# A change to a kernel

A Trainium2 kernel in raw Bass for eight cores. Each change is traced through the code before it is run; then its result is given, and at the end why.

## The inputs

From the reference program:

~~~python
D_MODEL = 1024
BATCH = 8
SEQ = 2048
DEPTH = 2
CHUNK = 64
N_MEM = 256
EPS = 1e-6
N_SUBLAYER_NORMS = 6
GDN_HEADS = 4
GDN_DK = 128
GDN_DV = 128
GDN_QK = GDN_HEADS * GDN_DK
GDN_VW = GDN_HEADS * GDN_DV
GDN_QKV = 2 * GDN_QK + GDN_VW
CONV_W = 4
MLA_HEADS = 4
MLA_Q_RANK = 256
MLA_KV_RANK = 256
MLA_NOPE = 128
MLA_ROPE = 64
MLA_V = 128
MLA_VW = MLA_HEADS * MLA_V
MLA_SCALE = (MLA_NOPE + MLA_ROPE) ** -0.5
ROPE_BASE = 10000.0
Q_BLOCK = 128
E_SECTIONS = (GDN_QKV, GDN_VW, GDN_HEADS, GDN_HEADS, MLA_Q_RANK, MLA_KV_RANK, MLA_ROPE)
E_IN = GDN_QKV + GDN_VW + 2 * GDN_HEADS + MLA_Q_RANK + MLA_KV_RANK + MLA_ROPE
E_MIX = GDN_VW + MLA_VW
LRU_WIDTH = D_MODEL
LRU_BLOCKS = 4
LRU_BW = LRU_WIDTH // LRU_BLOCKS
LRU_C = 8.0
XA_HEADS = 4
XA_HD = D_MODEL // XA_HEADS
D_FF = ((8 * D_MODEL + 3 * 256 - 1) // (3 * 256)) * 256
N_EVEN = (DEPTH + 1) // 2
N_ODD = DEPTH // 2
def setup_inputs(seed: int = 0) -> dict:
    key = jax.random.key(seed)
    ks = list(jax.random.split(key, 40))
    f32 = jnp.float32
    def nrm(shape, fan_in):
        return jax.random.normal(ks.pop(), shape, f32) * (fan_in ** -0.5)
    def gain(shape):
        return 1.0 + 0.05 * jax.random.normal(ks.pop(), shape, f32)
    def small(shape):
        return 0.01 * jax.random.normal(ks.pop(), shape, f32)
    x = jax.random.normal(ks.pop(), (BATCH, SEQ, D_MODEL), f32)
    mem = jax.random.normal(ks.pop(), (BATCH, N_MEM, D_MODEL), f32)
    offset = jax.random.randint(ks.pop(), (BATCH, 1), 0, 64, dtype=jnp.int32) * CHUNK
    positions = (offset + jnp.arange(SEQ, dtype=jnp.int32)[None, :]).astype(jnp.int32)
    e_a_log = jnp.log(jax.random.uniform(ks.pop(), (N_EVEN, GDN_HEADS), f32, 1.0, 16.0))
    dt = jnp.exp(jax.random.uniform(ks.pop(), (N_EVEN, GDN_HEADS), f32,
                                    math.log(1e-3), math.log(1e-1)))
    e_dt_bias = dt + jnp.log(-jnp.expm1(-dt))
    a0 = jax.random.uniform(ks.pop(), (N_ODD, LRU_WIDTH), f32, 0.9, 0.999)
    o_a_param = jnp.log(a0) - jnp.log1p(-a0)
    return {
        "x": x,
        "mem": mem,
        "positions": positions,
        "norm_gains": gain((DEPTH, N_SUBLAYER_NORMS, D_MODEL)),
        "mem_norm": gain((D_MODEL,)),
        "e_w_in": nrm((N_EVEN, D_MODEL, E_IN), D_MODEL),
        "e_conv_w": nrm((N_EVEN, CONV_W, GDN_QKV), CONV_W),
        "e_a_log": e_a_log,
        "e_dt_bias": e_dt_bias,
        "e_o_norm": gain((N_EVEN, GDN_DV)),
        "e_q_norm": gain((N_EVEN, MLA_Q_RANK)),
        "e_kv_norm": gain((N_EVEN, MLA_KV_RANK)),
        "e_w_uq": nrm((N_EVEN, MLA_Q_RANK, MLA_HEADS * (MLA_NOPE + MLA_ROPE)), MLA_Q_RANK),
        "e_w_ukv": nrm((N_EVEN, MLA_KV_RANK, MLA_HEADS * (MLA_NOPE + MLA_V)), MLA_KV_RANK),
        "e_w_out": nrm((N_EVEN, E_MIX, D_MODEL), E_MIX),
        "o_w_in": nrm((N_ODD, D_MODEL, 2 * LRU_WIDTH), D_MODEL),
        "o_conv_w": nrm((N_ODD, CONV_W, LRU_WIDTH), CONV_W),
        "o_conv_b": small((N_ODD, LRU_WIDTH)),
        "o_gate_a_w": nrm((N_ODD, LRU_BLOCKS, LRU_BW, LRU_BW), LRU_BW),
        "o_gate_a_b": small((N_ODD, LRU_WIDTH)),
        "o_gate_x_w": nrm((N_ODD, LRU_BLOCKS, LRU_BW, LRU_BW), LRU_BW),
        "o_gate_x_b": small((N_ODD, LRU_WIDTH)),
        "o_a_param": o_a_param,
        "o_w_out": nrm((N_ODD, LRU_WIDTH, D_MODEL), LRU_WIDTH),
        "xa_wq": nrm((DEPTH, D_MODEL, D_MODEL), D_MODEL),
        "xa_wkv": nrm((DEPTH, D_MODEL, 2 * D_MODEL), D_MODEL),
        "xa_wo": nrm((DEPTH, D_MODEL, D_MODEL), D_MODEL),
        "ffn_w_in": nrm((DEPTH, D_MODEL, 2 * D_FF), D_MODEL),
        "ffn_w_out": nrm((DEPTH, D_FF, D_MODEL), D_FF),
    }
~~~

## The kernel

This version passes the check below. Parts that the changes do not touch are left out, as marked.

~~~python
import numpy as np
import ml_dtypes
import concourse.bass as bass
import concourse.mybir as mybir
from concourse.bass_utils import run_bass_kernel_spmd
F32 = mybir.dt.float32
BF16 = mybir.dt.bfloat16
I32 = mybir.dt.int32
AF = mybir.ActivationFunctionType
ALU = mybir.AluOpType
AX = mybir.AxisListType
SIZE = {F32: 4, BF16: 2, I32: 4}
T = 2048
D = 1024
# ... lines 15 to 19 left out
SB_LO = 16512
# ... lines 21 to 24 left out
        self.sem = sem
# ... lines 26 to 28 left out
    def up(self, *event, by=1):
        self.n += by
        self.counts[event] = self.n
        return by
    def at(self, *event):
        return 1 if self.known is None else self.known[event]
# ... lines 35 to 46 left out
class Map:
    def __init__(self, nc, lo=SB_LO, hi=SB_HI, tag=""):
        self.nc = nc
        self.top = lo
        self.hi = hi
        self.tag = tag
        self.n = 0
    def tile(self, name, shape, dtype, parts=128):
        size = SIZE[dtype]
        for s in shape:
            size *= s
        off = (self.top + 63) // 64 * 64
        assert off + size <= self.hi, "SBUF is full at " + name
        self.top = off + size
        self.n += 1
        t = self.nc.alloc_sbuf_tensor_at("%s_%s%d" % (name, self.tag, self.n), [parts] + list(shape), dtype, offset=off)
        return t[tuple(slice(None) for _ in range(len(shape) + 1))]
# ... lines 64 to 80 left out
def lay_out(nc, plan):
    k = K()
    k.nc = nc
    k.S = Sems(nc, plan)
# ... lines 85 to 89 left out
    k.ps = nc.alloc_psum_tensor("ps", [128, 4096], F32)
# ... lines 91 to 104 left out
    k.ones_bf = m.tile("ones_bf", (128,), BF16)
# ... lines 106 to 113 left out
    core = m.top
# ... lines 115 to 123 left out
    mx = Map(nc, SB_LO, SB_LO + 65536, "f")
    k.hT = mx.tile("hT", (8, T), BF16)
    k.xs = [mx.tile("xs", (D,), F32) for _ in range(8)]
    mx = Map(nc, SB_LO + 32768, SB_LO + 65536, "w")
# ... lines 128 to 142 left out
    mx = Map(nc, SB_LO, SB_LO + 65536, "x")
    k.g_all, k.lnb, k.beta_all, k.gc_all, k.egc, k.egl, k.edec, k.bg, k.lrq, k.lrk, k.r1, k.col = [
        mx.tile(name, (16, 4), F32) for name in ("g_all", "lnb", "beta_all", "gc_all", "egc", "egl", "edec", "bg",
                                                 "lrq", "lrk", "r1", "col")]
    k.lr = mx.tile("lr", (16, 8), F32)
    k.alog = mx.tile("alog", (4,), F32)
    k.dtb = mx.tile("dtb", (4,), F32)
    k.on_col = mx.tile("on_col", (1,), F32)
    k.triu = mx.tile("triu", (128,), F32)
    k.ones_f = mx.tile("ones_f", (128,), F32)
    k.ident_f = mx.tile("ident_f", (128,), F32)
    k.maskA = mx.tile("maskA", (128,), F32)
    k.maskS = mx.tile("maskS", (128,), F32)
    k.same01 = mx.tile("same01", (128,), BF16)
    k.off01 = mx.tile("off01", (128,), BF16)
    k.ssn, k.rsn, k.mhalf = [mx.tile(name, (4,), F32) for name in ("ssn", "rsn", "mhalf")]
    k.gbT = k.junk.bitcast(F32)[0:64, 0:256].rearrange("p (w t) -> p w t", t=128)
    k.sqo, k.dtS = [k.gain[:, 512 * j:512 * j + 512].rearrange("p (h d) -> p h d", d=128) for j in range(2)]
    k.dtA = mx.tile("dtA", h4, F32)
    k.gR = [mx.tile("gR", (2, 4, 128), F32) for _ in range(3)]
    k.S_f = mx.tile("S_f", h4, F32)
    k.egcR = mx.tile("egcR", h4, F32)
    k.decA, k.decAb = [[mx.tile(name, h4, F32) for _ in range(2)] for name in ("decA", "decAb")]
    k.S_b, k.vnew, k.outa = [mx.tile(name, h4, BF16) for name in ("S_b", "vnew", "outa")]
    k.aqkT, k.kdec, k.vb = [
# ... lines 168 to 184 stand in the diff
    k.o1, k.o2 = [mx.tile("o", (T,), BF16) for _ in range(2)]
    m.top = mix
    k.PTm = [m.tile("PTm", (512,), BF16) for _ in range(8)]
    k.rec = m.tile("rec", (512,), F32)
    m.top = cossin
    k.e_wout = m.tile("e_wout", (8, D), BF16)
    m.top = mix + 10752
    k.e_tmp = [m.tile("tmp", (D,), F32)]
    m.top = core
    k.e_tmp.append(m.tile("tmp", (D,), F32))
    m.top = base
# ... lines 196 to 203 left out
    k.PT = [m.tile("PT", (8, 128), BF16) for _ in range(2)]
    k.mx = [m.tile("mx", (4,), F32) for _ in range(2)]
# ... lines 206 to 208 left out
    low = m.top
    assert m.top <= SB_HI // 64 * 64 - 4 * 16384
    m.top = SB_HI // 64 * 64 - 4 * 16384
# ... lines 212 to 217 left out
    for at in (mix, base + 57344 + 1024):
        m.top = at
        k.mem_nT.append(m.tile("mem_nT", (8, 256), BF16))
        k.kT.append(m.tile("kT", (8, 256), BF16))
    m.top = base
# ... lines 223 to 231 left out
    k.f_tmp.append(m.tile("tmp", (D,), F32))
    k.sgate = [k.f_tmp[0][:, 0:512], k.f_tmp[0][:, 512:1024]]
    m.top = base
# ... lines 235 to 253 left out
    m.top = lru
    k.o_tmp = [m.tile("tmp", (D,), F32) for _ in range(2)]
    return k
def bank(k, b, n=1):
    return k.ps[:, b * 512:(b + n) * 512]
# ... lines 259 to 266 left out
def stage_end(k, eng, who, st):
    eng.drain().then_inc(k.S("stage_end").sem, k.S("stage_end").up(who, st))
def stage_begin(k, eng, st):
    i = STAGES.index(st)
    if i > 0:
        eng.wait_ge(k.S("stage_end").sem, 5 * i)
def act_norm_sums(k, st, tiles):
    act, S = k.nc.scalar, k.S
# ... lines 275 to 282 left out
def act_norm_rstd(k, st, tiles):
    act, S = k.nc.scalar, k.S
# ... lines 285 to 288 left out
    act.activation(out=k.rs[:, a:b], in_=k.ss[:, a:b], func=AF.Ln, bias=float(D * EPS)).then_inc(
        r.sem, r.up(st, a, "ln"))
    act.wait_ge(r.sem, r.n)
    act.activation(out=k.rs[:, a:b], in_=k.rs[:, a:b], func=AF.Exp, scale=-0.5).then_inc(r.sem, r.up(st, a))
def act_norm_hT(k, st, tiles, hT, col0, banks):
    act, S = k.nc.scalar, k.S
# ... lines 295 to 300 left out
    dve, S = k.nc.vector, k.S
# ... lines 302 to 320 left out
    pe, S = k.nc.tensor, k.S
# ... lines 322 to 331 left out
def sp_gain(k, st, row):
    S = k.S
    k.nc.sync.dma_start(out=k.gain, in_=row.partition_broadcast(128)).then_inc(S("gain_in").sem, S("gain_in").up(st, by=16))
def dve_gain(k, st):
    S = k.S
# ... lines 337 to 339 left out
def act_post(k, st, t, py):
    act, S = k.nc.scalar, k.S
# ... lines 342 to 350 left out
    act.activation(out=k.rs2[:, t:t + 1], in_=k.ss2[:, t:t + 1], func=AF.Ln, bias=float(D * EPS)).then_inc(
        q.sem, q.up(st, t, "ln"))
    act.wait_ge(q.sem, q.n)
    act.activation(out=k.rs2[:, t:t + 1], in_=k.rs2[:, t:t + 1], func=AF.Exp, scale=-0.5).then_inc(
        r.sem, r.up(st, t))
def dve_post(k, st, i, t, py, tmp, tiles):
    dve, S = k.nc.vector, k.S
# ... lines 358 to 362 left out
def pool_post(k, st, i, t, tmp):
    pool, S = k.nc.gpsimd, k.S
    pool.wait_ge(S("dve_post").sem, S("dve_post").at(st, t))
    pool.tensor_tensor(out=k.x[:, t, :], in0=k.x[:, t, :], in1=tmp[i % 2], op=ALU.add).then_inc(
        S("pool_x").sem, S("pool_x").up(st, t))
def pe_out(k, st, src, wout, base):
    pe, S = k.nc.tensor, k.S
# ... lines 370 to 375 left out
        py = bank(k, base + 2 * (i % 2), 2)
# ... lines 377 to 383 left out
    pe, S = k.nc.tensor, k.S
# ... lines 385 to 389 left out
def act_out(k, st, base):
    act, S, l = k.nc.scalar, k.S, int(st[-1])
    a, sq, q = S("xa_act"), S("act_sumsq"), S("act_post_sq")
    for t in range(18):
        if t < 16:
            act_post(k, st, t, bank(k, base + 2 * (t % 2), 2))
        if t == 2:
# ... lines 397 to 403 left out
            act.activation(out=k.rsm, in_=k.ssm, func=AF.Ln, bias=float(D * EPS)).then_inc(a.sem, a.up(l, "memln"))
            act.wait_ge(a.sem, a.n)
            act.activation(out=k.rsm, in_=k.rsm, func=AF.Exp, scale=-0.5).then_inc(a.sem, a.up(l, "memrs"))
# ... lines 407 to 414 left out
    act, S = k.nc.scalar, k.S
# ... lines 416 to 429 left out
    dve, S = k.nc.vector, k.S
# ... lines 431 to 448 left out
def sp_front(k):
    sp, S, d = k.nc.sync, k.S, k.dram
    xv = d["x"].rearrange("(t p) d -> p t d", p=128)
    for t in range(16):
        if t == 1:
            sp_gain(k, "mla", d["norm_gains"][0, 0, :])
            sp.dma_start(out=k.ident, in_=d["ident_bf"]).then_inc(S("ident_in").sem, S("ident_in").up(by=16))
        if t == 3:
            sp.dma_start(out=k.posi, in_=d["positions"].partition_broadcast(128)).then_inc(
                S("pos_in").sem, S("pos_in").up("pos", by=16))
            sp.dma_start(out=k.invf, in_=d["inv_freq"]).then_inc(S("pos_in").sem, S("pos_in").up("all", by=16))
        if t == 6:
            for name, dst in (("ones_bf", k.ones_bf), ("rank_cols", k.rank_cols), ("conv_cols", k.conv_cols),
                              ("kmask_bf", k.ka[64:AUG, :])):
                sp.dma_start(out=dst, in_=d[name]).then_inc(
                    S("consts").sem, S("consts").up("all" if name == "kmask_bf" else name, by=16))
# ... lines 465 to 467 left out
        sp.dma_start(out=k.xs[t % 8], in_=xv[:, t, :]).then_inc(s.sem, s.up(t, by=16))
    stage_end(k, sp, "sp", "front")
def pool_front(k):
    pool, S, d = k.nc.gpsimd, k.S, k.dram
    w_in = d["e_w_in"][0].rearrange("(kc kp) n -> kp kc n", kp=128)
    g = S("front_pool")
    for name, dst, c0, c1 in (("wlat", k.wlat, 2056, 2568), ("wkr", k.wkr, 2568, 2632), ("wz", k.wz, 1536, 2048),
                              ("wab", k.wab, 2048, 2056)):
        pool.dma_start(out=dst, in_=w_in[:, :, c0:c1]).then_inc(S(name + "_in").sem, S(name + "_in").up(by=16))
# ... lines 477 to 481 left out
    for hf in range(2):
# ... lines 483 to 490 left out
        for c in range(12):
# ... lines 492 to 496 left out
            if hf == 0 and c == 8:
                pool.wait_ge(S("dve_h").sem, S("dve_h").at("front", 9))
                pool.dma_start(out=k.wz1, in_=w_in[:, :, 1536:2048]).then_inc(S("wz1_in").sem, S("wz1_in").up(by=16))
# ... lines 500 to 502 left out
def pool_group_load(k, n):
    pool, S = k.nc.gpsimd, k.S
# ... lines 505 to 508 left out
    pool.dma_start(out=k.wsl[n % 6], in_=k.dram["e_w_in"][0].rearrange("(kc kp) n -> kp kc n", kp=128)[
        :, :, c * 128:(c + 1) * 128]).then_inc(s.sem, s.up(n, by=16))
def pool_front_rstd(k, t):
    pool, S = k.nc.gpsimd, k.S
# ... lines 513 to 515 left out
    pool.tensor_scalar(out=col, in0=k.ss[:, t:t + 1], scalar1=float(D * EPS), scalar2=None, op0=ALU.add).then_inc(
# ... lines 517 to 520 left out
    pool, S = k.nc.gpsimd, k.S
# ... lines 522 to 530 left out
    pe, S = k.nc.tensor, k.S
# ... lines 532 to 589 left out
    pe, S = k.nc.tensor, k.S
# ... lines 591 to 605 left out
    pe, S = k.nc.tensor, k.S
# ... lines 607 to 618 left out
    pe, S = k.nc.tensor, k.S
# ... lines 620 to 630 left out
    pe, S = k.nc.tensor, k.S
# ... lines 632 to 646 left out
def pe_sums(k, hf, c):
    pe, S = k.nc.tensor, k.S
# ... lines 649 to 656 left out
    act, S = k.nc.scalar, k.S
# ... lines 658 to 690 left out
    act, S = k.nc.scalar, k.S
# ... lines 692 to 695 left out
    act, S = k.nc.scalar, k.S
# ... lines 697 to 703 left out
    act, S = k.nc.scalar, k.S
# ... lines 705 to 709 left out
    act, S = k.nc.scalar, k.S
# ... lines 711 to 717 left out
    act, S = k.nc.scalar, k.S
# ... lines 719 to 724 left out
            r.sem, r.up(tb, j, "ln"))
# ... lines 726 to 728 left out
    act, S = k.nc.scalar, k.S
# ... lines 730 to 732 left out
        before = (hf, c - 3) if c >= 3 else (0, 9 + c)
# ... lines 734 to 737 left out
    act, S = k.nc.scalar, k.S
# ... lines 739 to 745 left out
    dve, S = k.nc.vector, k.S
# ... lines 747 to 770 left out
    dve, S = k.nc.vector, k.S
# ... lines 772 to 778 left out
    dve, S = k.nc.vector, k.S
# ... lines 780 to 806 left out
    dve, S = k.nc.vector, k.S
# ... lines 808 to 828 left out
    dve, S = k.nc.vector, k.S
# ... lines 830 to 870 left out
    pe, S = k.nc.tensor, k.S
# ... lines 872 to 917 left out
    pe, S = k.nc.tensor, k.S
# ... lines 919 to 930 left out
    pe, S = k.nc.tensor, k.S
# ... lines 932 to 934 left out
    pe, S = k.nc.tensor, k.S
# ... lines 936 to 958 left out
    pe, S = k.nc.tensor, k.S
# ... lines 960 to 967 left out
    pe, S = k.nc.tensor, k.S
# ... lines 969 to 973 left out
    pe, S = k.nc.tensor, k.S
# ... lines 975 to 977 left out
    pe, S = k.nc.tensor, k.S
# ... lines 979 to 981 left out
        pe.wait_ge(a.sem, a.at(i - 1, "S"))
# ... lines 983 to 991 left out
    pe, S = k.nc.tensor, k.S
# ... lines 993 to 1003 left out
    pe, S = k.nc.tensor, k.S
    pe.wait_ge(S("gdn_dve").sem, S("gdn_dve").at(i, "outa"))
    turns(pe, bf4(k, 7, 0), k.outa, k.ident).then_inc(S("gdn_pe").sem, S("gdn_pe").up(i, "outT"))
def act_gdn(k):
    act, S = k.nc.scalar, k.S
# ... lines 1009 to 1012 left out
    act.activation(out=k.alog, in_=k.alog, func=AF.Exp).then_inc(a.sem, a.up("alog"))
    act.activation(out=k.lnb, in_=k.abraw[:, :, 4:8], func=AF.Exp, scale=-1.0).then_inc(a.sem, a.up("e-b"))
    act.activation(out=k.lr, in_=k.ssq, func=AF.Ln, bias=EPS).then_inc(a.sem, a.up("lr"))
    act.wait_ge(a.sem, a.at("e-b"))
    act.activation(out=k.lnb, in_=k.lnb, func=AF.Ln, bias=1.0).then_inc(a.sem, a.up("lnb"))
    act.wait_ge(v.sem, v.at("dt"))
    act.activation(out=k.g_all, in_=k.g_all, func=AF.Exp).then_inc(a.sem, a.up("ge"))
    act.wait_ge(a.sem, a.n)
    act.activation(out=k.g_all, in_=k.g_all, func=AF.Ln, bias=1.0).then_inc(a.sem, a.up("gl"))
    act.activation(out=k.beta_all, in_=k.lnb, func=AF.Exp, scale=-1.0).then_inc(a.sem, a.up("beta"))
    act.wait_ge(e.sem, e.at("sums"))
    act.activation(out=flat(k.egc), in_=bank(k, 6)[:, 0:64], func=AF.Exp).then_inc(a.sem, a.up("egc"))
    act.activation(out=flat(k.egl), in_=bank(k, 6)[:, 64:128], func=AF.Exp).then_inc(a.sem, a.up("egl"))
    act.wait_ge(v.sem, v.at("edec0"))
    act.activation(out=flat(k.edec), in_=flat(k.edec), func=AF.Exp).then_inc(a.sem, a.up("edec"))
    act.wait_ge(v.sem, v.at("bg0"))
    act.activation(out=flat(k.bg), in_=flat(k.bg), func=AF.Exp).then_inc(a.sem, a.up("bg"))
# ... lines 1030 to 1032 left out
def act_gdn_round(k, p):
    act, S = k.nc.scalar, k.S
# ... lines 1035 to 1053 left out
        act.wait_ge(v.sem, v.at(r, "S"))
        act.copy(out=k.S_b, in_=k.S_f).then_inc(a.sem, a.up(r, "S"))
# ... lines 1056 to 1068 left out
    if there(j):
# ... lines 1070 to 1072 left out
        act.activation(out=k.egcR, in_=k.gR[j % 3][:, 0, :, :], func=AF.Exp).then_inc(a.sem, a.up(j, "egcR"))
        act.wait_ge(e.sem, e.at(j, "W"))
        act.activation(out=k.wT[j % 2], in_=b4(k, chain(k, j)), func=AF.Copy, scale=-1.0).then_inc(
            a.sem, a.up(j, "W"))
    if there(r):
# ... lines 1078 to 1081 left out
        act.activation(out=k.mixT[:, 0:4, blk], in_=bf4(k, 7, 0), func=AF.Copy, scale=k.on_col[:, 0:1]).then_inc(
# ... lines 1083 to 1087 left out
    act, S = k.nc.scalar, k.S
# ... lines 1089 to 1100 left out
    act, S = k.nc.scalar, k.S
# ... lines 1102 to 1104 left out
    act, S = k.nc.scalar, k.S
# ... lines 1106 to 1111 left out
def dve_gdn(k):
    dve, S = k.nc.vector, k.S
# ... lines 1114 to 1120 left out
    dve.tensor_tensor(out=k.g_all, in0=k.abraw[:, :, 0:4], in1=k.dtb.unsqueeze(1).to_broadcast([128, 16, 4]),
                      op=ALU.add).then_inc(v.sem, v.up("dt"))
# ... lines 1123 to 1128 left out
    dve.tensor_scalar(out=k.lrq, in0=k.lr[:, :, 0:4], scalar1=-0.5, scalar2=-0.5 * float(np.log(128.0)), op0=ALU.mult,
                      op1=ALU.add).then_inc(v.sem, v.up("lrq"))
# ... lines 1131 to 1148 left out
    dve.tensor_tensor(out=k.bg, in0=k.r1, in1=k.gc_all, op=ALU.add).then_inc(v.sem, v.up("bg0"))
    dve.wait_ge(v.sem, v.at("edec1"))
    dve.tensor_tensor(out=k.edec, in0=k.edec, in1=k.lrk, op=ALU.add).then_inc(v.sem, v.up("edec0"))
# ... lines 1152 to 1156 left out
def dve_gdn_round(k, p):
    dve, S = k.nc.vector, k.S
# ... lines 1159 to 1193 left out
    if there(r):
        dve.wait_ge(e.sem, e.at(r, "dS"))
        dve.wait_ge(a.sem, a.at(r - 1, "S") if r else a.at("egl"))
# ... lines 1197 to 1199 left out
        ins.then_inc(v.sem, v.up(r, "S"))
# ... lines 1201 to 1203 left out
        dve.tensor_reduce(out=k.ssn, in_=k.sqo, axis=AX.X, op=ALU.add).then_inc(v.sem, v.up(r, "ssn"))
# ... lines 1205 to 1222 left out
def dve_Y(k, i, j):
    dve, S = k.nc.vector, k.S
# ... lines 1225 to 1228 left out
        dve.wait_ge(g.sem, g.at(i, "Y0"))
    else:
        dve.wait_ge(v.sem, v.at(i, "Y", j - 1))
    dve.tensor_tensor(out=Y[(j + 1) % 2], in0=b4(k, chain(k, i) + 2), in1=Y[j % 2], op=ALU.add).then_inc(
        v.sem, v.up(i, "Y", j))
# ... lines 1234 to 1239 stand in the diff
    for p in range(-1, 18):
        pool_gdn_round(k, p)
    stage_end(k, pool, "pool", "gdn")
def pool_gdn_round(k, p):
    pool, S = k.nc.gpsimd, k.S
# ... lines 1245 to 1255 left out
    if there(n):
        gR = k.gR[n % 3]
        pool.wait_ge(S("gR%d_in" % (n % 3)).sem, S("gR%d_in" % (n % 3)).at(n))
        for w, dt, mask, what in ((1, k.dtS, k.maskS, "dtS"), (0, k.dtA, k.maskA, "dtA")):
            if n:
                pool.wait_ge(a.sem, a.at(n - 1, "decAb" if w else "decA"))
            pool.tensor_tensor(out=dt, in0=gR[:, w], in1=bc_h(mask), op=ALU.add).then_inc(g.sem, g.up(n, what))
# ... lines 1263 to 1266 left out
    if there(r):
# ... lines 1268 to 1270 left out
        pool.tensor_scalar(out=k.rsn, in0=k.ssn, scalar1=1.0 / 128, scalar2=EPS, op0=ALU.mult, op1=ALU.add).then_inc(
# ... lines 1272 to 1281 left out
def sp_gdn(k):
    sp, S = k.nc.sync, k.S
# ... lines 1284 to 1286 left out
    for t, src in ((k.alog, d["e_a_log"][0]), (k.dtb, d["e_dt_bias"][0])):
        sp.dma_start(out=t, in_=src.partition_broadcast(128)).then_inc(
            S("gdn_consts").sem, S("gdn_consts").up("gates", by=16))
    for name, t in (("triu_f32", k.triu), ("ones_f32", k.ones_f), ("maskA_f32", k.maskA), ("maskS_f32", k.maskS),
                    ("ident_f32", k.ident_f), ("same01_bf", k.same01), ("off01_bf", k.off01)):
        sp.dma_start(out=t, in_=d[name]).then_inc(S("gdn_consts2").sem, S("gdn_consts2").up(name, by=16))
    sp.dma_start(out=k.on_col, in_=d["e_o_norm"][0].rearrange("(p o) -> p o", o=1)).then_inc(
        S("gdn_consts2").sem, S("gdn_consts2").up("all", by=16))
    sp.wait_ge(S("gdn_dve").sem, S("gdn_dve").at("gbT"))
    for w in range(2):
        sp.dma_start(out=k.gates[w], in_=k.gbT[:, w, :]).then_inc(S("gates_out").sem, S("gates_out").up(w, by=16))
    sp.wait_ge(S("gates_out").sem, 32)
    for i in range(16):
# ... lines 1300 to 1303 left out
        for w in range(2):
            sp.dma_start(out=k.gR[n][:, w, :, :], in_=k.gates[w, 4 * i:4 * i + 4, :].partition_broadcast(128)).then_inc(
                S("gR%d_in" % n).sem, S("gR%d_in" % n).up(i if w else (i, 0), by=16))
    stage_end(k, sp, "sp", "gdn")
AUG = 82
UNITS_A = [(h, g) for h in range(4) for g in range(4)]
def tops(u):
    g = UNITS_A[u][1]
    out = []
    for j in range(4):
        nk = (4 * g + j + 1) * 128
        out.append((j, 0, 0, min(nk, 1024)))
        if nk > 1024:
            out.append((j, 1, 1024, nk))
    return out
def turn(u, what):
    n = sum(len(tops(w)) + 1 for w in range(u))
# ... lines 1321 to 1330 left out
def share(u, kb):
    if u + 1 >= 16:
        return [], False
    steps = 4 * UNITS_A[u][1] + 4
    n = len(tops(u + 1))
    lo, hi = [min(n, x * n // (steps - 2)) for x in (kb, kb + 1)]
    return list(range(lo, hi)), kb == steps - 2
def nth(u, kb):
    return sum(4 * UNITS_A[w][1] + 4 for w in range(u)) + kb
def step_of(n):
    u = 0
    while n >= 4 * UNITS_A[u][1] + 4:
# ... lines 1343 to 1348 stand in the diff
    for h in range(4):
        sp.dma_start(out=k.qa[h][64:AUG, :], in_=d["qmask_bf"]).then_inc(S("qmask_in").sem, S("qmask_in").up(h, by=16))
    sp.wait_ge(S("pool_qrope").sem, S("pool_qrope").at(3, 1))
    r = S("qrope_in")
    for h in range(4):
        for j, o in enumerate((k.o1, k.o2)):
            sp.dma_start(out=k.qa[h][32 * j:32 * j + 32, :], in_=o[32 * h:32 * h + 32, :]).then_inc(
                r.sem, r.up(h, j, by=16))
# ... lines 1357 to 1372 stand in the diff
        pool.wait_ge(S("dve_qrope").sem, S("dve_qrope").at(tb, 1))
        pool.tensor_tensor(out=k.o1[:, tbs], in0=k.rot[0], in1=k.rot[1], op=ALU.subtract).then_inc(q.sem, q.up(tb, 0))
        pool.wait_ge(S("dve_qrope").sem, S("dve_qrope").at(tb, 3))
        pool.tensor_tensor(out=k.o2[:, tbs], in0=k.rot[2], in1=k.rot[3], op=ALU.add).then_inc(q.sem, q.up(tb, 1))
    w_o = d["e_w_out"][0].rearrange("(kc kp) n -> kp kc n", kp=128)
# ... lines 1378 to 1383 stand in the diff
    what, h, tb = PROJ[n]
    return (k.S("dve_v") if what == "v" else k.S("act_qk")), PROJ[n]
def pe_mla(k):
    pe, S = k.nc.tensor, k.S
    stage_begin(k, pe, "mla")
    pe.wait_ge(S("wu_in").sem, S("wu_in").at("ukv"))
    for tb in range(4):
# ... lines 1391 to 1393 left out
        for j in range(2):
            c0 = 512 + 128 * j
            mm(pe, bank(k, 2 * (tb % 2) + j), [(k.wuq[:, kc, c0:c0 + 128], k.c_qnT[:, kc, tbs]) for kc in range(2)]
               ).then_inc(S("pe_qrope").sem, S("pe_qrope").up(tb, j))
    for n, (what, h, tb) in enumerate(PROJ):
# ... lines 1399 to 1403 left out
        if what == "q":
            ins = mm(pe, pb, [(k.wuq[:, kc, h * 128:(h + 1) * 128], k.c_qnT[:, kc, tbs]) for kc in range(2)])
        elif what == "k":
            ins = mm(pe, pb, [(k.wukv[:, kc, h * 128:(h + 1) * 128], k.c_kvnT[:, kc, tbs]) for kc in range(2)])
        else:
            t = tb * 4 + h
            ins = mm(pe, pb, [(k.c_kvnT[:, kc, t * 128:(t + 1) * 128], k.wukv[:, kc, 512:1024]) for kc in range(2)])
        ins.then_inc(S("pe_proj").sem, S("pe_proj").up(what, h, tb))
    pe.wait_ge(S("act_qk").sem, S("act_qk").at("k", 3, 3))
    pe.wait_ge(S("dve_v").sem, S("dve_v").at("v", 3, 3))
    pe.wait_ge(S("qrope_in").sem, S("qrope_in").at(3, 1))
    pe.wait_ge(S("qmask_in").sem, S("qmask_in").at(3))
# ... lines 1416 to 1434 stand in the diff
        w, prior = turn_before(n)
        s = k.S("dve_top")
        k.nc.tensor.wait_ge(s.sem, s.at(w, prior))
def pe_top(k, u, what):
    pe, S = k.nc.tensor, k.S
    h, g = UNITS_A[u]
    j, _, c0, c1 = tops(u)[what]
# ... lines 1442 to 1444 left out
    for c in range(c0, c1, 512):
        ce = min(c + 512, c1)
        ins = mm(pe, out[:, c - c0:ce - c0], [(k.qn[h][:, blk], k.kn[h][:, c:ce]),
# ... lines 1448 to 1450 left out
    pe, S = k.nc.tensor, k.S
# ... lines 1452 to 1457 left out
def group_cols(u, kb):
    g = UNITS_A[u][1]
    q0 = max(0, kb - 4 * g) * 128
    return q0, slice(g * 512 + q0, (g + 1) * 512)
# ... lines 1462 to 1474 stand in the diff
def pe_pv(k, u, kb):
    pe, S = k.nc.tensor, k.S
    h, g = UNITS_A[u]
# ... lines 1478 to 1490 stand in the diff
    for what, h, tb in PROJ:
        if what == "v":
            continue
        act.wait_ge(S("pe_proj").sem, S("pe_proj").at(what, h, tb))
# ... lines 1495 to 1522 stand in the diff
    stage_begin(k, dve, "mla")
    dve.memset(k.mz, 0.0).then_inc(S("dve_neg").sem, S("dve_neg").up("zero"))
    q = S("dve_qrope")
    for tb in range(4):
# ... lines 1527 to 1531 left out
        for j, (x, table) in enumerate(((x1, k.cos), (x2, k.sin), (x1, k.sin), (x2, k.cos))):
            dve.tensor_tensor(out=k.rot[j], in0=x, in1=table[:, tbs], op=ALU.mult).then_inc(q.sem, q.up(tb, j))
    for n, (what, h, tb) in enumerate(PROJ):
        if what == "v":
            dve.wait_ge(S("pe_proj").sem, S("pe_proj").at(what, h, tb))
            dve.tensor_copy(out=k.Vm[:, tb * 4 + h, :], in_=bank(k, 4 + n % 4)).then_inc(
                S("dve_v").sem, S("dve_v").up(what, h, tb))
    for what in range(len(tops(0))):
        dve_top(k, 0, what)
    dve_row(k, 0)
    for u in range(16):
        for kb in range(4 * UNITS_A[u][1] + 4):
            tiles, row = share(u, kb)
            for what in tiles:
# ... lines 1546 to 1552 stand in the diff
    j, place, c0, c1 = tops(u)[what]
    dve.wait_ge(S("pe_top").sem, S("pe_top").at(u, what))
    if what == 0 and u:
        dve.wait_ge(S("dve_neg").sem, S("dve_neg").at(u - 1))
    dve.tensor_reduce(out=k.tops[:, place, j:j + 1], in_=bank(k, top_bank(u, what), 2)[:, 0:c1 - c0], axis=AX.X,
                      op=ALU.max).then_inc(S("dve_top").sem, S("dve_top").up(u, what))
def dve_row(k, u):
    dve, S = k.nc.vector, k.S
    h, g = UNITS_A[u]
# ... lines 1562 to 1575 left out
                             op1=ALU.subtract).then_inc(m.sem, m.up(u))
    dve.wait_ge(S("pe_top").sem, S("pe_top").at(u, -1))
    dve.tensor_copy(out=k.qa[h][64:66, g * 512:(g + 1) * 512], in_=bank(k, top_bank(u, -1))[64:66, :]).then_inc(
        t.sem, t.up(u, -1))
def dve_norm_out(k, u):
    dve, S = k.nc.vector, k.S
# ... lines 1582 to 1588 stand in the diff
    kv = d["xa_wkv"][l].rearrange("(kc kp) n -> kp kc n", kp=128)
    for name, t, src in (("xwk", k.xwk, kv[:, :, 0:D]),
                         ("xwqT", k.xwqT, d["xa_wqT"][l].rearrange("(c p) n -> p c n", p=128)),
                         ("xwv", k.xwv, kv[:, :, D:2 * D])):
        s = S(name + "_in")
        pool.dma_start(out=t, in_=src).then_inc(s.sem, s.up(l, by=16))
def pool_xa_last_weight(k, l):
    pool, S, d = k.nc.gpsimd, k.S, k.dram
    pool.wait_ge(S("xa_pe").sem, S("xa_pe").at(l, "memT", 1))
    pool.dma_start(out=k.xwo, in_=d["xa_wo"][l].rearrange("(c p) n -> p c n", p=128)).then_inc(
        S("xwo_in").sem, S("xwo_in").up(l, by=16))
def pool_xa(k, l):
    pool, S, d = k.nc.gpsimd, k.S, k.dram
    st = "xa%d" % l
    g = S("pool_post")
    for t in range(16):
        col = k.rs2[:, t:t + 1]
        pool.wait_ge(S("act_post_sq").sem, S("act_post_sq").at(st, t))
        pool.tensor_scalar(out=col, in0=k.ss2[:, t:t + 1], scalar1=float(D * EPS), scalar2=None, op0=ALU.add).then_inc(
# ... lines 1608 to 1612 left out
        if t == 2:
# ... lines 1614 to 1616 left out
            pool.dma_start(out=k.wout1, in_=d["ffn_w_out"][l].rearrange("(fc fp) n -> fp fc n", fp=128)[:, 0:11, :]
                           ).then_inc(S("wout1_in").sem, S("wout1_in").up(l, by=16))
# ... lines 1619 to 1622 left out
def sp_xa(k, l):
    sp, S, d = k.nc.sync, k.S, k.dram
# ... lines 1625 to 1628 left out
    sp.dma_start(out=k.gain2, in_=d["norm_gains"][l, 3, :].partition_broadcast(128)).then_inc(
        S("gain2_in").sem, S("gain2_in").up(l, by=16))
    sp.wait_ge(S("pe_y").sem, S("pe_y").at(st, 0))
    sp.dma_start(out=k.gain3, in_=d["norm_gains"][l, 4, :].partition_broadcast(128)).then_inc(
        S("gain3_in").sem, S("gain3_in").up(l, by=16))
    stage_end(k, sp, "sp", "out%d" % l)
def pe_xa(k, l):
    pe, S = k.nc.tensor, k.S
# ... lines 1637 to 1643 left out
    for kc in range(8):
# ... lines 1645 to 1680 left out
    pe, S = k.nc.tensor, k.S
# ... lines 1682 to 1692 left out
    pe, S = k.nc.tensor, k.S
# ... lines 1694 to 1706 left out
    pe, S = k.nc.tensor, k.S
# ... lines 1708 to 1717 left out
def pe_xa_PT(k, l, t):
    pe, S = k.nc.tensor, k.S
    a, v, e = S("xa_act"), S("xa_dve"), S("xa_pe")
    pe.wait_ge(v.sem, v.at(l, "P", t))
    if t:
        pe.wait_ge(a.sem, a.at(l, "PT", t - 1))
# ... lines 1724 to 1726 left out
    ins.then_inc(e.sem, e.up(l, "PT", t))
def pe_xa_out(k, l, t):
    pe, S = k.nc.tensor, k.S
    st = "xa%d" % l
    a, v = S("xa_act"), S("xa_dve")
    pe.wait_ge(a.sem, a.at(l, "PT", t))
# ... lines 1733 to 1737 left out
    py = bank(k, 4 + 2 * (t % 2), 2)
# ... lines 1739 to 1742 left out
def act_xa(k, l):
    act, S = k.nc.scalar, k.S
# ... lines 1745 to 1748 left out
    act.activation(out=k.rs, in_=k.ss, func=AF.Ln, bias=float(D * EPS)).then_inc(rs.sem, rs.up(("xa", l), "ln"))
    act.wait_ge(rs.sem, rs.n)
    act.activation(out=k.rs, in_=k.rs, func=AF.Exp, scale=-0.5).then_inc(rs.sem, rs.up(("xa", l), 0))
    act_memory(k, l, "kT", k.kT[l])
    for kc in (0, 2, 4, 6):
# ... lines 1754 to 1760 left out
    for n in range(17):
        if 8 <= n < 16:
            act_ffn_hT(k, l, n - 8, 0)
        if n >= 1:
            t = n - 1
            act.wait_ge(e.sem, e.at(l, "PT", t))
            if t >= 2:
                act.wait_ge(S("pe_y").sem, S("pe_y").at(st, t - 2))
            act.copy(out=k.PT[t % 2], in_=bank_bf(k, 1).rearrange("p (c t) -> p c t", t=128)).then_inc(
                a.sem, a.up(l, "PT", t))
# ... lines 1771 to 1786 left out
    act, S = k.nc.scalar, k.S
# ... lines 1788 to 1792 left out
    act, S = k.nc.scalar, k.S
# ... lines 1794 to 1798 left out
def act_xa_exp(k, l, t):
    act, S = k.nc.scalar, k.S
# ... lines 1801 to 1803 left out
    if t >= 2:
        act.wait_ge(e.sem, e.at(l, "PT", t - 2))
# ... lines 1806 to 1809 left out
def dve_xa(k, l):
    dve, S = k.nc.vector, k.S
    st = "xa%d" % l
    e, a, v, h = S("xa_pe"), S("xa_act"), S("xa_dve"), S("dve_h")
    scale = 256.0 ** -0.5
# ... lines 1815 to 1823 left out
    for kc in (1, 3, 5, 7):
# ... lines 1825 to 1830 left out
    for n in range(17):
        if n < 16:
            p = n % 2
            dve.wait_ge(e.sem, e.at(l, "S", n))
            if n >= 2:
                dve.wait_ge(a.sem, a.at(l, "exp", n - 2))
            dve.tensor_reduce(out=k.mx[p], in_=bank(k, 2, 2).rearrange("p (h m) -> p h m", m=256), axis=AX.X,
                              op=ALU.max).then_inc(v.sem, v.up(l, "mx", n))
            dve.wait_ge(v.sem, v.n)
            dve.tensor_scalar(out=k.nmx[p], in0=k.mx[p], scalar1=-scale, scalar2=None, op0=ALU.mult).then_inc(
# ... lines 1841 to 1865 left out
    dve, S = k.nc.vector, k.S
# ... lines 1867 to 1871 left out
    dve, S = k.nc.vector, k.S
# ... lines 1873 to 1877 left out
def pool_ffn_wgu(k, l, n):
    pool, S = k.nc.gpsimd, k.S
# ... lines 1880 to 1883 left out
    pool.dma_start(out=k.wgu[n % 2], in_=k.dram["ffn_w_in"][l, g]).then_inc(w.sem, w.up(l, n, by=16))
def pool_ffn_rstd(k, l, t):
    pool, S = k.nc.gpsimd, k.S
# ... lines 1887 to 1889 left out
    pool.tensor_scalar(out=col, in0=k.ss[:, t:t + 1], scalar1=float(D * EPS), scalar2=None, op0=ALU.add).then_inc(
# ... lines 1891 to 1893 left out
def pool_ffn(k, l):
    pool, S, d = k.nc.gpsimd, k.S, k.dram
    st = "ffn%d" % l
    w_out = d["ffn_w_out"][l].rearrange("(fc fp) n -> fp fc n", fp=128)
    for n in range(2, 22):
        pool_ffn_wgu(k, l, n)
        if n < 8:
            a, b = 2 * n - 4, min(2 * n - 2, 11)
            pool.dma_start(out=k.wout2[:, a:b, :], in_=w_out[:, 11 + a:11 + b, :]).then_inc(
                S("wout2_in").sem, S("wout2_in").up(l, n, by=16))
# ... lines 1904 to 1914 left out
def sp_ffn(k, l):
    sp, S, d = k.nc.sync, k.S, k.dram
# ... lines 1917 to 1919 left out
    if l == 0:
        sp.wait_ge(S("dve_h").sem, S("dve_h").at(("ffn", 0), 15))
        sp.dma_start(out=k.gain3, in_=d["norm_gains"][1, 0, :].partition_broadcast(128)).then_inc(
            S("lru_gain_in").sem, S("lru_gain_in").up(by=16))
# ... lines 1924 to 1931 left out
    pe, S = k.nc.tensor, k.S
# ... lines 1933 to 1941 left out
    pe, S = k.nc.tensor, k.S
# ... lines 1943 to 1984 left out
    act, S = k.nc.scalar, k.S
# ... lines 1986 to 1992 left out
    act, S = k.nc.scalar, k.S
# ... lines 1994 to 1998 left out
    act, S = k.nc.scalar, k.S
# ... lines 2000 to 2022 left out
    dve, S = k.nc.vector, k.S
# ... lines 2024 to 2030 left out
    dve, S = k.nc.vector, k.S
# ... lines 2032 to 2060 left out
    pool, S = k.nc.gpsimd, k.S
# ... lines 2062 to 2094 left out
    pool, S, n = k.nc.gpsimd, k.S, UNITS[u][0]
# ... lines 2096 to 2101 left out
    pool, S, d, n = k.nc.gpsimd, k.S, k.dram, UNITS[u][0]
# ... lines 2103 to 2112 left out
    pool, S = k.nc.gpsimd, k.S
# ... lines 2114 to 2121 left out
    pool, S = k.nc.gpsimd, k.S
# ... lines 2123 to 2128 left out
    sp, S, d = k.nc.sync, k.S, k.dram
    stage_begin(k, sp, "lru")
    sp.dma_start(out=k.lru_cols, in_=d["lru_cols"]).then_inc(S("lru_cols_in").sem, S("lru_cols_in").up(by=16))
# ... lines 2132 to 2135 left out
    pe, S = k.nc.tensor, k.S
# ... lines 2137 to 2180 left out
    pe, S = k.nc.tensor, k.S
# ... lines 2182 to 2192 left out
    pe, S = k.nc.tensor, k.S
# ... lines 2194 to 2211 left out
    act, S = k.nc.scalar, k.S
# ... lines 2213 to 2274 left out
    act, S = k.nc.scalar, k.S
# ... lines 2276 to 2282 left out
    act, S = k.nc.scalar, k.S
# ... lines 2284 to 2288 left out
    act, S = k.nc.scalar, k.S
# ... lines 2290 to 2297 left out
    dve, S = k.nc.vector, k.S
# ... lines 2299 to 2345 left out
    dve, S = k.nc.vector, k.S
# ... lines 2347 to 2352 left out
    dve, S = k.nc.vector, k.S
# ... lines 2354 to 2374 left out
    pool, S, d = k.nc.gpsimd, k.S, k.dram
# ... lines 2376 to 2399 left out
    S, d = k.S, k.dram
# ... lines 2401 to 2498 left out
    nc, _ = build(plan)
# ... lines 2500 to 2516 left out
        for name, _, _ in INPUTS:
# ... lines 2518 to 2526 left out
~~~

## The check

Each version is built for the chip and then run in the instruction-level simulator with its race detector on. The run must end, and the outputs must be finite and agree with the reference within bounds. A version can fail by a data race, a semaphore race, a deadlock, NaN or inf, wrong values, a read of memory that it has not written, or a refusal by the build. The simulator fills memory that was never written with NaN and refuses most reads of bytes that still belong to an earlier tile. The race detector takes semaphore waits and drains, with what follows from them, as order. Queue order serves between TensorE's matmuls and transposes, except in the row-tile case below; on another engine it does not order a compute instruction's write after an earlier compute instruction's read, whatever the distance. It also counts as data races, when nothing orders them, two engines on one PSUM bank and 32-partition quadrant, reads included; two matmuls from different row tiles of one tiling mode into one bank and quadrant; and two Pool instructions in which different Q7 cores both read or both write the same 16 partitions, the cores being counted from each operand's start partition. A wait on an engine's compute instruction covers its earlier compute instructions. Most reads of SBUF or PSUM bytes last written under another tensor's name are refused, padding included.

## Change 1, to the kernel above

~~~diff
--- before.py
+++ after.py
@@ -168,17 +168,21 @@
         [mx.tile(name, h4, BF16) for _ in range(3)] for name in ("aqkT", "kdec", "vb")]
     k.U0, k.Lo, k.kbg, k.TT, k.wT, k.qgT = [
         [mx.tile(name, h4, BF16) for _ in range(2)] for name in ("U0", "Lo", "kbg", "TT", "wT", "qgT")]
+    assert mx.top <= SB_LO + 65536 - 7168
+    mx = Map(nc, SB_LO + 65536 - 7168, SB_LO + 65536, "u")
+    k.wuq = mx.tile("wuq", (2, 768), BF16)
+    k.wukv = mx.tile("wukv", (2, 1024), BF16)
     mm_ = Map(nc, k.mix_lo + 16384, k.mix_lo + 32768, "y")
     k.Pb, k.Qb, k.Yb = [
         [[mm_.tile(name, h4, BF16) for _ in range(2)] for _ in range(2)] for name in ("Pb", "Qb", "Yb")]
     m.top = core
-    k.wuq = m.tile("wuq", (2, 768), BF16)
-    k.wukv = m.tile("wukv", (2, 1024), BF16)
     k.kn = [m.tile("kn", (T,), BF16) for _ in range(4)]
     k.Vm = m.tile("Vm", (16, 512), BF16)
     k.qa = [m.tile("qa", (T,), BF16) for _ in range(4)]
     k.mz = m.tile("mz", (4, 66), BF16)
     k.tops = m.tile("tops", (2, 4), F32)
+    k.acc = [m.tile("acc", (512,), F32) for _ in range(2)]
+    k.ones_a = m.tile("ones_a", (128,), F32)
     k.qn = [k.mixT[:, 4 + h, :] for h in range(4)]
     mx = Map(nc, SB_LO, SB_LO + 65536, "q")
     k.rot = [mx.tile("rot", (512,), F32) for _ in range(4)]
@@ -1234,6 +1238,10 @@
 def pool_gdn(k):
     pool, S, d = k.nc.gpsimd, k.S, k.dram
     stage_begin(k, pool, "gdn")
+    pool.dma_start(out=k.wuq, in_=d["w_uq"].rearrange("(kc kp) n -> kp kc n", kp=128)).then_inc(
+        S("wu_in").sem, S("wu_in").up("uq", by=16))
+    pool.dma_start(out=k.wukv, in_=d["w_ukv"].rearrange("(kc kp) n -> kp kc n", kp=128)).then_inc(
+        S("wu_in").sem, S("wu_in").up("ukv", by=16))
     pool.wait_ge(S("gdn_consts2").sem, S("gdn_consts2").at("all"))
     pool.wait_ge(S("gdn_dve").sem, S("gdn_dve").at("col"))
     pool.wait_ge(S("gdn_dve").sem, S("gdn_dve").at("mhalf"))
@@ -1343,6 +1351,22 @@
         n -= 4 * UNITS_A[u][1] + 4
         u += 1
     return u, n
+SLOTS = []
+for _u in range(16):
+    for _kb in range(4 * UNITS_A[_u][1] + 4):
+        SLOTS.append((_u, _kb))
+        if _kb == 2 and _u:
+            SLOTS.append((_u - 1, "sum"))
+SLOTS.append((15, "sum"))
+SLOT_NO = {what: n for n, what in enumerate(SLOTS)}
+def slot_free(k, eng, n):
+    S = k.S
+    if n >= 2:
+        u, kb = SLOTS[n - 2]
+        if kb == "sum":
+            eng.wait_ge(S("act_rec").sem, S("act_rec").at(u, "ln"))
+        else:
+            eng.wait_ge(S("act_exp").sem, S("act_exp").at(u, kb))
 def sp_mla(k):
     sp, S, d = k.nc.sync, k.S, k.dram
     stage_begin(k, sp, "mla")
@@ -1357,16 +1381,15 @@
     sp.wait_ge(r.sem, r.n)
     xv = d["x"].rearrange("(t p) d -> p t d", p=128)
     for q in range(4):
+        if q == 3:
+            sp.wait_ge(S("act_qk").sem, S("act_qk").at("k", 3, 3))
+            sp.wait_ge(S("dve_v").sem, S("dve_v").at("v", 3, 3))
         sp.dma_start(out=k.x[:, q * 4:(q + 1) * 4, :], in_=xv[:, q * 4:(q + 1) * 4, :]).then_inc(
             S("x_in").sem, S("x_in").up(q, by=16))
     stage_end(k, sp, "sp", "mla")
 def pool_mla(k):
     pool, S, d = k.nc.gpsimd, k.S, k.dram
     stage_begin(k, pool, "mla")
-    pool.dma_start(out=k.wuq, in_=d["w_uq"].rearrange("(kc kp) n -> kp kc n", kp=128)).then_inc(
-        S("wu_in").sem, S("wu_in").up("uq", by=16))
-    pool.dma_start(out=k.wukv, in_=d["w_ukv"].rearrange("(kc kp) n -> kp kc n", kp=128)).then_inc(
-        S("wu_in").sem, S("wu_in").up("ukv", by=16))
     q = S("pool_qrope")
     for tb in range(4):
         tbs = slice(tb * 512, (tb + 1) * 512)
@@ -1378,6 +1401,19 @@
     for h in range(2):
         pool.dma_start(out=k.e_wout[:, 4 * h:4 * h + 4, :], in_=w_o[:, 4 * h:4 * h + 4, :]).then_inc(
             S("wout_in").sem, S("wout_in").up("out0" if h else ("out0", 0), by=16))
+    s = S("pool_acc")
+    pool.memset(k.ones_a, 1.0).then_inc(s.sem, s.up("ones"))
+    for n, (u, kb) in enumerate(x for x in SLOTS if x[1] != "sum"):
+        q0, _ = group_cols(u, kb)
+        acc, PT = k.acc[u % 2][:, q0:512], k.PTm[n % 8][:, 0:512 - q0]
+        pool.wait_ge(S("act_exp").sem, S("act_exp").at(u, kb))
+        if kb == 0:
+            if u >= 2:
+                pool.wait_ge(S("pe_sums").sem, S("pe_sums").at(u - 2))
+            pool.tensor_copy(out=acc, in_=PT).then_inc(s.sem, s.up(u, kb))
+        else:
+            pool.wait_ge(s.sem, s.n)
+            pool.tensor_tensor(out=acc, in0=acc, in1=PT, op=ALU.add).then_inc(s.sem, s.up(u, kb))
     stage_end(k, pool, "pool", "mla")
 PROJ = [(what, h, tb) for tb in range(4) for h in range(4) for what in ("q", "k", "v")]
 def proj_done(k, n):
@@ -1416,19 +1452,31 @@
     for what in range(len(tops(0))):
         pe_top(k, 0, what)
     pe_row(k, 0)
-    for u in range(16):
-        steps = 4 * UNITS_A[u][1] + 4
-        pe_scoresT(k, u, 0)
-        for kb in range(steps):
-            if kb + 1 < steps:
-                pe_scoresT(k, u, kb + 1)
+    pe_slot(k, 0)
+    for n, (u, kb) in enumerate(SLOTS):
+        first = n + 1 < len(SLOTS) and SLOTS[n + 1][1] == 0
+        if n + 1 < len(SLOTS) and not first:
+            pe_slot(k, n + 1)
+        if kb != "sum":
             tiles, row = share(u, kb)
             for what in tiles:
                 pe_top(k, u + 1, what)
             if row:
                 pe_row(k, u + 1)
             pe_pv(k, u, kb)
+        if first:
+            pe_slot(k, n + 1)
     stage_end(k, pe, "pe", "mla")
+def pe_slot(k, n):
+    pe, S = k.nc.tensor, k.S
+    u, kb = SLOTS[n]
+    if kb != "sum":
+        pe_scoresT(k, u, kb)
+        return
+    slot_free(k, pe, n)
+    pe.wait_ge(S("pool_acc").sem, S("pool_acc").at(u, 4 * UNITS_A[u][1] + 3))
+    pe.matmul(bank(k, 4 + n % 2), k.ones_a, k.acc[u % 2], start=True, stop=True).then_inc(
+        S("pe_sums").sem, S("pe_sums").up(u))
 def pe_wait_turn(k, u, what):
     n = turn(u, what)
     if n >= 2:
@@ -1462,13 +1510,12 @@
 def pe_scoresT(k, u, kb):
     pe, S = k.nc.tensor, k.S
     h, g = UNITS_A[u]
-    n = nth(u, kb)
+    n = SLOT_NO[u, kb]
     q0, cols = group_cols(u, kb)
     blk = slice(kb * 128, (kb + 1) * 128)
     if kb == 0:
         pe.wait_ge(S("dve_top").sem, S("dve_top").at(u, -1))
-    if n >= 2:
-        pe.wait_ge(S("act_exp").sem, S("act_exp").at(*step_of(n - 2)))
+    slot_free(k, pe, n)
     mm(pe, bank(k, 4 + n % 2)[:, 0:512 - q0], [(k.kn[h][:, blk], k.qn[h][:, cols]),
                                                (k.ka[0:AUG, blk], k.qa[h][0:AUG, cols])]
        ).then_inc(S("pe_scores").sem, S("pe_scores").up(u, kb))
@@ -1478,13 +1525,12 @@
     n = nth(u, kb)
     q0, _ = group_cols(u, kb)
     stop = kb == 4 * g + 3
-    if kb == 0 and u:
-        pe.wait_ge(S("dve_oT").sem, S("dve_oT").at(u - 1))
+    if kb == 0 and u >= 2:
+        pe.wait_ge(S("dve_oT").sem, S("dve_oT").at(u - 2))
     pe.wait_ge(S("act_exp").sem, S("act_exp").at(u, kb))
     PT = k.PTm[n % 8][:, 0:512 - q0]
-    pe.matmul(bank(k, 6)[:, q0:512], k.Vm[:, kb, h * 128:(h + 1) * 128], PT, start=(kb == 0), stop=stop)
-    pe.matmul(bank(k, 7)[:, q0:512], k.ones_bf, PT, start=(kb == 0), stop=stop).then_inc(
-        S("pe_pv").sem, S("pe_pv").up(u, kb))
+    pe.matmul(bank(k, 6 + u % 2)[:, q0:512], k.Vm[:, kb, h * 128:(h + 1) * 128], PT, start=(kb == 0),
+              stop=stop).then_inc(S("pe_pv").sem, S("pe_pv").up(u, kb))
 def act_mla(k):
     act, S = k.nc.scalar, k.S
     stage_begin(k, act, "mla")
@@ -1495,28 +1541,31 @@
         dst = k.qn[h] if what == "q" else k.kn[h]
         act.copy(out=dst[:, tb * 512:(tb + 1) * 512], in_=bank(k, 4 + PROJ.index((what, h, tb)) % 4)).then_inc(
             S("act_qk").sem, S("act_qk").up(what, h, tb))
-    for u in range(16):
-        for kb in range(4 * UNITS_A[u][1] + 4):
+    for u, kb in SLOTS:
+        if kb == "sum":
+            act_rec(k, u)
+        else:
             act_expT(k, u, kb)
-        act_rec(k, u)
     stage_end(k, act, "act", "mla")
 def act_rec(k, u):
     act, S = k.nc.scalar, k.S
     r = S("act_rec")
-    act.wait_ge(S("pe_pv").sem, S("pe_pv").at(u, 4 * UNITS_A[u][1] + 3))
+    act.wait_ge(S("pe_sums").sem, S("pe_sums").at(u))
     if u:
         act.wait_ge(S("dve_oT").sem, S("dve_oT").at(u - 1))
-    act.activation(out=k.rec, in_=bank(k, 7), func=AF.Ln).then_inc(r.sem, r.up(u, "ln"))
+    act.activation(out=k.rec, in_=bank(k, 4 + SLOT_NO[u, "sum"] % 2), func=AF.Ln).then_inc(r.sem, r.up(u, "ln"))
     act.wait_ge(r.sem, r.n)
     act.activation(out=k.rec, in_=k.rec, func=AF.Exp, scale=-1.0).then_inc(r.sem, r.up(u))
 def act_expT(k, u, kb):
     act, S = k.nc.scalar, k.S
     n = nth(u, kb)
+    b = 4 + SLOT_NO[u, kb] % 2
     w = 512 - group_cols(u, kb)[0]
     act.wait_ge(S("pe_scores").sem, S("pe_scores").at(u, kb))
     if n >= 8:
         act.wait_ge(S("pe_pv").sem, S("pe_pv").at(*step_of(n - 8)))
-    act.activation(out=k.PTm[n % 8][:, 0:w], in_=bank(k, 4 + n % 2)[:, 0:w], func=AF.Exp, scale=192.0 ** -0.5
+        act.wait_ge(S("pool_acc").sem, S("pool_acc").at(*step_of(n - 8)))
+    act.activation(out=k.PTm[n % 8][:, 0:w], in_=bank(k, b)[:, 0:w], func=AF.Exp, scale=192.0 ** -0.5
                    ).then_inc(S("act_exp").sem, S("act_exp").up(u, kb))
 def dve_mla(k):
     dve, S = k.nc.vector, k.S
@@ -1546,7 +1595,9 @@
                 dve_top(k, u + 1, what)
             if row:
                 dve_row(k, u + 1)
-        dve_norm_out(k, u)
+            if kb == 3 and u:
+                dve_norm_out(k, u - 1)
+    dve_norm_out(k, 15)
     stage_end(k, dve, "dve", "mla")
 def dve_top(k, u, what):
     dve, S = k.nc.vector, k.S
@@ -1582,7 +1633,7 @@
     h, g = UNITS_A[u]
     o = S("dve_oT")
     dve.wait_ge(S("act_rec").sem, S("act_rec").at(u))
-    dve.tensor_tensor(out=k.qn[h][:, g * 512:(g + 1) * 512], in0=bank(k, 6), in1=k.rec, op=ALU.mult).then_inc(
+    dve.tensor_tensor(out=k.qn[h][:, g * 512:(g + 1) * 512], in0=bank(k, 6 + u % 2), in1=k.rec, op=ALU.mult).then_inc(
         o.sem, o.up(u))
 def pool_xa_weights(k, l):
     pool, S, d = k.nc.gpsimd, k.S, k.dram
~~~

### Trace

1. Hunks, in order.
   - Layout: `wuq` and `wukv` move from `core` to a new map "u" on the last 7168 bytes below SB_LO + 65536. `acc` (two [512] F32) and `ones_a` ([128] F32) join `m` after `tops`.
   - `pool_gdn` gains the two weight DMAs on `wu_in`.
   - `SLOTS`, `SLOT_NO` and `slot_free` are new.
   - `sp_mla`: the q == 3 load of x waits for `act_qk` and `dve_v`.
   - `pool_mla`: loses the weight DMAs; gains the `ones_a` memset and the accumulate loop (`pool_acc`).
   - `pe_mla`: loop over slots. `pe_slot` adds an fp32 matmul into bank 4 + n % 2 (`pe_sums`).
   - `pe_scoresT`: bank by slot number.
   - `pe_pv`: bank 6 + u % 2, no ones matmul, `dve_oT` wait at u - 2.
   - `act_mla`, `act_rec`, `act_expT`: slot order, the `pe_pv` wait replaced by `pe_sums`, and an extra `pool_acc` wait.
   - `dve_mla`, `dve_norm_out`: output one unit late, bank 6 + u % 2.

2. Space. `wuq` is 2·768·2 = 3072 bytes and `wukv` 4096, exactly 7168, both multiples of 64. Does map "x" reach them? Its tiles: 12·256 = 3072, `lr` 512, `alog`/`dtb`/`on_col` 192, five masks 2560, `same01`/`off01` 512, `ssn`/`rsn`/`mhalf` 192, `dtA` 2048, `gR` 12288, `S_f` and `egcR` 4096, `decA`/`decAb` 8192, six bf16 tiles 6144, twelve more 12288. That is 52096, below 58368, so the assert holds. `m` loses 7168 bytes and gains 4608, so it shrinks.

3. Are the weights safe at the new place? The DMAs come after `stage_begin(k, pool, "gdn")`, which follows every engine's drain of the front stage. In mla, `rot`, `o1` and `o2` take the first 16 KiB of their map. Assuming x lies at SB_LO, as its 65536 bytes and the new wait suggest (its tile line is left out), quarter 3 covers 49152 to 65536 and so both weights. It waits `act_qk` ("k", 3, 3) and `dve_v` ("v", 3, 3), evacuations of the last k and v projections. The last q projection is earlier on TensorE, where matmuls complete in order. PE still waits `wu_in` "ukv", value 32 after two DMAs of 16. This closes.

4. `acc` contents. At kb = 0, q0 = max(0, -4g)·128 = 0, so `tensor_copy` writes all 512 columns before any add. At u = 1 (g = 1), kb = 5, q0 = 128: the add covers 128:512 and PT has 384 columns. Each add waits `s.n` for its predecessor. Both operands are in SBUF and start at partition 0, so every Q7 core keeps its own partitions. At u ≥ 2, kb = 0 waits `pe_sums` at u - 2, the last reader of that buffer. `ones_a` is written by the first increment of `pool_acc`, so PE's later wait covers it. Both operands of the sum matmul are fp32, and its 512 fp32 outputs fill one bank. Closed.

5. `PTm` reuse. At n ≥ 8, `act_expT` waits `pe_pv` and `pool_acc` at `step_of(n - 8)`, both readers of slot n % 8. Numbering by `nth` agrees with the Pool enumerate, since "sum" entries are filtered out. Closed.

6. Banks 4 and 5. The first slots are (0,0) to (0,3), (1,0), (1,1), (1,2), (0,"sum"), (1,3). The sum is index 7, bank 5; it waits index 5, `act_exp` (1,1). Index 9, (1,4), again bank 5, waits `act_rec` (0,"ln"). The score reader uses `SLOT_NO` % 2 and the sum reader likewise. Closed.

7. Deadlock? PE at slot (u,2) issues sum u - 1, needing `pool_acc` of unit u - 1, whose exps precede on ScalarE. ScalarE then does rec u - 1, needing `dve_oT` at u - 2, made by VectorE at (u - 1, 3). VectorE at (u, 3) waits `act_rec` (u - 1); PE has already issued that sum at (u, 2). For a four-step unit, `dve_row` sits at kb = 2 and `dve_norm_out` at 3, both before `pe_slot` of the next (·,0). Pool's copy for u needs sum u - 2, emitted during unit u - 1. The waits run backwards in slot order. No cycle appears.

8. Banks 6 and 7. At u ≥ 2, kb = 0 waits `dve_oT` at u - 2, which read the same bank. The opposite order is the question: what proves the last `pe_pv` of u finished before `dve_norm_out(u)` reads bank 6 + u % 2? The old `act_rec` waited `pe_pv` at (u, last); the new one waits in its place `act.wait_ge(S("pe_sums").sem, S("pe_sums").at(u))`. `dve_norm_out` has only `dve.wait_ge(S("act_rec").sem, S("act_rec").at(u))`. So sum u must come after `pe_pv(u, last)` on PE.

9. First trip, u = 0: at n = 3, (0,3), the next slot is (1,0), so `first` is true and `pe_pv(0,3)` precedes `pe_slot(4)`. Sum 0 is issued at n = 6, much later. By the Trainium skill's TensorE page, matmuls start and complete in program order, so the wait on sum 0 covers it. Middle, u = 3: its last step is (3,15), and sum 3 is issued at n of (4,2), after `pe_pv(3,15)`. Closed for u up to 14.

10. Last trip, u = 15 (g = 3, kb 0 to 15). `SLOTS.append((15, "sum"))` puts the sum directly after (15,15). At n of (15,15), `SLOTS[n + 1][1]` is "sum", not 0, so `first` is false and
   `if n + 1 < len(SLOTS) and not first: pe_slot(k, n + 1)`
   issues sum 15 before `pe_pv(k, 15, 15)` in the same trip. Sum 15 waits `pool_acc` (15,15) and slot (15,14); neither depends on that pv. Hence `pe_sums` at 15 says nothing about `pe_pv(15,15)`.

11. Could another wait order it? `pe_pv(15,15)` writes bank 7, columns 384:512 (q0 = (15 - 12)·128), after waiting `act_exp` (15,15). ScalarE's rec 15 waits `pe_sums` 15 and `dve_oT` 14; the latter is produced at VectorE's (15,3). VectorE then waits `act_rec` 15 and reads all of bank 7. `share(15, kb)` returns nothing, so VectorE has no late PE wait from tops or rows. No chain runs from `pe_pv(15,15)` to that read, nor from the read to the write. The PSUM page also requires one bank and quadrant to be kept apart between engines.

12. Weighing. Layout, accumulation, slots, `PTm` and waits close. The unordered pair in step 11 exists on every run, whether or not timing lets the short matmul finish before two activations; the detector counts order, not luck. Timing would probably leave the values right and nothing hangs, so the forecast is a data race on PSUM bank 7 between the last PV matmul of unit 15 and VectorE's `dve_norm_out(15)`.

Verdict before the run: it fails with a data race (chance of passing: 4 in 100).

### Result

The version failed with a data race.

~~~text
PsumBankConflict: PSUM bank conflict (core 0): DVE READ(ps) and the earlier PE WRITE(ps) both use PSUM bank 7, partitions 0-31, and nothing orders them: the earlier instruction is PE instruction #3926 and engine DVE is only synchronized with PE instructions through #3925.
Prior Instruction I-5330 :  PE Matmult out=[dt.float32@ps_set+3968:[[4096, 128], [1, 128]]] in=[dt.bfloat16@PTm_50_195_set:[[512, 128], [1, 128]], dt.bfloat16@Vm_33_172_set+8064:[[8192, 128], [1, 128]]] start_tensor_calc=False stop_tensor_calc=True tile_size=(128, 128) tile_position=(0, 0)  update:S[pe_pv]++1
Current Instruction I-19789 : DVE TensorTensor out=[dt.bfloat16@mixT_12_54_set+15872:[[16384, 128], [1, 512]]] in=[dt.float32@ps_set+3584:[[4096, 128], [1, 512]], dt.float32@rec_51_196_set:[[512, 128], [1, 512]]] op=AluOpType.mult  update:S[dve_oT]++1
~~~

## Trying a fix

Step 10 found it. PE instruction #3926, I-5330, at ps+3968 = 3584 + 384 for 128 columns, is `pe_pv(k, 15, 15)`; #3925, the limit of VectorE's knowledge, is sum 15, issued just before it. I-19789 is `dve_norm_out(15)`, reading bank 7 from 3584.

~~~diff
--- before.py
+++ after.py
@@ -1455,5 +1455,5 @@
     pe_slot(k, 0)
     for n, (u, kb) in enumerate(SLOTS):
-        first = n + 1 < len(SLOTS) and SLOTS[n + 1][1] == 0
+        first = n + 1 < len(SLOTS) and (SLOTS[n + 1][1] == 0 or SLOTS[n + 1] == (15, "sum"))
         if n + 1 < len(SLOTS) and not first:
             pe_slot(k, n + 1)
~~~

Sum 15 is now issued after `pe_pv(k, 15, 15)`, so the existing chain `pe_sums`, `act_rec`, VectorE covers that matmul. Sums 0 to 14 keep their places and no count changes. The pv waits only for `act_exp` (15,15), which sum 15 already needs through Pool, so no cycle arises. The remaining risk is a fault in the following stages, or wrong values, that the early stop hid. Chance of passing: 90 in 100.

The patched version passed the check.

The run confirms the order: with sum 15 behind `pe_pv(k, 15, 15)`, the existing waits cover that write, and nothing hidden showed in the simulator; the patched version was not run on a chip. The patch cures the fault and keeps every part of the change, giving up only the issue of the last sum ahead of the last PV matmul. Restoring the `pe_pv` wait in `act_rec` is another place, not tried.

## Why change 1 failed

The check requires order between two engines on one PSUM bank and quadrant, and a wait on an instruction does not cover what its engine issues after that instruction. Before the change, `act_rec` itself waited for the unit's last `pe_pv`, so VectorE was ordered after it. On a chip, by the PSUM page, an overlap of the two is a collision error, and the colliding read mostly gets wrong data. The two activations of `act_rec` stand between sum 15 and the read, but nothing makes the read wait for the matmul issued after sum 15. Whether the two would meet on a chip was not tried.

The trace in hindsight. The forecast was right. Steps 10 and 11 decided the case, and both hold.

Step 2's count is false, though its conclusion stands. It counts six bf16 tiles, but the line with `for _ in range(3)` makes three each of `aqkT`, `kdec` and `vb`, so with `S_b`, `vnew` and `outa` there are twelve. At the step's own 1024 bytes a tile, map "x" takes 58240 bytes and not 52096, which is 128 below 58368, so the assert still holds.

Step 2's sum rests on `h4`, whose definition is left out, and step 3 says itself that the place of x is assumed. Step 12's remark on timing is a guess that the detector's report does not test. The patched version, which moves only the last sum, passed the check, so the conclusions of steps 2 to 9 on space, weight reuse, `acc`, `PTm`, banks 4 and 5, deadlock and units 0 to 14 met no contradiction there.

To carry over. When a wait on one matmul is replaced by a wait on another as proof that an accumulation is finished, check in every trip of a reordered loop, the first and the last included, that the new one is issued after the old one, or that another wait orders the reader after the old one.
